# A change to a kernel

A Trainium2 kernel in Tile. Each change is traced through the code before it is run; then its result is given, and at the end why.

## The inputs

From the reference program:

~~~python
D_MODEL = 1024
BATCH = 1
SEQ = 512
DEPTH = 2
HEAD_DIM = 64
ROT_DIM = HEAD_DIM // 4
ROPE_THETA = 500000.0
Q_BLOCK = 128
EPS = 1e-6
NEG = -1e30
PLE_DIM = 256
DA_HEADS = 4
DA_QK = DA_HEADS * 2 * HEAD_DIM
DA_VDIM = 2 * HEAD_DIM
DA_WIDTH = DA_HEADS * DA_VDIM
DSA_HEADS = 8
DSA_WIDTH = DSA_HEADS * HEAD_DIM
IDX_HEADS = 8
IDX_DIM = 64
DSA_TOPK_MAX = 256
NSA_GROUPS = 2
NSA_HPG = 4
NSA_HEADS = NSA_GROUPS * NSA_HPG
NSA_WIDTH = NSA_HEADS * HEAD_DIM
KV_C = NSA_GROUPS * HEAD_DIM
CMP_LEN = 32
CMP_STRIDE = 16
CMP_HIDDEN = 128
SLC_BLOCK = 64
SLC_TOPN_MAX = 16
WINDOW = 512
FORCE_SCORE = 1e4
BRANCH_WIDTH = 512
N_BRANCH = 3
IN_SPLITS = (
    DA_QK, DA_QK, DA_WIDTH, BRANCH_WIDTH,
    DSA_WIDTH, HEAD_DIM, HEAD_DIM, BRANCH_WIDTH,
    IDX_HEADS * IDX_DIM, IDX_DIM, IDX_HEADS,
    NSA_WIDTH, KV_C, KV_C, KV_C, KV_C, KV_C, KV_C,
    BRANCH_WIDTH, NSA_HEADS * 3,
    N_BRANCH * D_MODEL,
)
N_IN = sum(IN_SPLITS)
kernel_name = "hybrid_diff_dsa_nsa_trunk"
def setup_inputs(seed: int = 0) -> dict:
    key = jax.random.key(seed)
    ks = jax.random.split(key, 20)
    def nrm(k, shape, scale):
        return jax.random.normal(k, shape, jnp.float32) * scale
    L, D = DEPTH, D_MODEL
    return {
        "x": nrm(ks[0], (BATCH, SEQ, D), 1.0),
        "p": nrm(ks[1], (DEPTH, BATCH, SEQ, PLE_DIM), 1.0),
        "positions": jnp.broadcast_to(jnp.arange(SEQ, dtype=jnp.int32)[None, :], (BATCH, SEQ)),
        "norm_g": 1.0 + nrm(ks[2], (L, D), 0.02),
        "w_in": nrm(ks[3], (L, D, N_IN), D ** -0.5),
        "diff_lambda": nrm(ks[4], (L, 4, HEAD_DIM), 0.1),
        "diff_subln_g": 1.0 + nrm(ks[5], (L, DA_VDIM), 0.02),
        "cmp_pe_k": nrm(ks[6], (L, CMP_LEN, HEAD_DIM), 0.1),
        "cmp_w1_k": nrm(ks[7], (L, CMP_LEN, HEAD_DIM, CMP_HIDDEN), (CMP_LEN * HEAD_DIM) ** -0.5),
        "cmp_w2_k": nrm(ks[8], (L, CMP_HIDDEN, HEAD_DIM), CMP_HIDDEN ** -0.5),
        "cmp_pe_v": nrm(ks[9], (L, CMP_LEN, HEAD_DIM), 0.1),
        "cmp_w1_v": nrm(ks[10], (L, CMP_LEN, HEAD_DIM, CMP_HIDDEN), (CMP_LEN * HEAD_DIM) ** -0.5),
        "cmp_w2_v": nrm(ks[11], (L, CMP_HIDDEN, HEAD_DIM), CMP_HIDDEN ** -0.5),
        "w_up": nrm(ks[12], (L, N_BRANCH, BRANCH_WIDTH, D), BRANCH_WIDTH ** -0.5),
        "w_out": nrm(ks[13], (L, D, D), D ** -0.5),
        "ple_norm_g": 1.0 + nrm(ks[14], (L, D), 0.02),
        "w_ple": nrm(ks[15], (L, PLE_DIM, D), PLE_DIM ** -0.5),
        "w_ple_gate": nrm(ks[16], (L, D, D), D ** -0.5),
        "final_norm_g": 1.0 + nrm(ks[17], (D,), 0.02),
    }
def setup_inputs(seed=0):
    import zlib
    import numpy as np
    out = dict(_drawn_inputs(seed))
    spreads = {}
    factors = {'norm_g': 3.873,
     'diff_subln_g': 8.0,
     'cmp_pe_k': 8.0,
     'cmp_w1_k': 3.009,
     'cmp_w2_k': 2.949,
     'cmp_pe_v': 5.053,
     'ple_norm_g': 117.28,
     'final_norm_g': 23.841}
    for name, (base, spread) in spreads.items():
        noise = np.random.default_rng([zlib.crc32(name.encode()), seed]).standard_normal(out[name].shape)
        drawn = base * np.exp(spread * noise) if base else spread * noise
        out[name] = __import__('jax').numpy.asarray(drawn.astype(out[name].dtype))
    for name, factor in factors.items():
        out[name] = (out[name] * factor).astype(out[name].dtype)
    return out
~~~

## The kernel

This version passes the check below. Parts that the changes do not touch are left out, as marked.

~~~python
import itertools
import math
import numpy as np
import concourse.bacc as bacc
import concourse.bass as bass
import concourse.tile as tile
from concourse import mybir
from concourse._compat import with_exitstack
from concourse.bass_utils import run_bass_kernel_spmd
F32 = mybir.dt.float32
F32R = mybir.dt.float32r
I32 = mybir.dt.int32
AF = mybir.ActivationFunctionType
ALU = mybir.AluOpType
AX = mybir.AxisListType
L, D, S, P = 2, 1024, 512, 128
KT, NQ = D // P, S // P
EPS = 1e-6
NEG = -1e30
USED = -3e38
NCMP, CW = 31, 32
ROUNDS = 16
NQB = 6
PV_LAG = 3
POOL_OUT = (2, 5)
A_TOPK = (0, 0, 1, 1)
C_TOPK = (0, 0, 1, 1)
NRAW = 4
NWS = 4
NKB = 10
THETA = 500000.0
SPLITS = (
# ... lines 33 to 38 left out
OFF = {}
# ... lines 40 to 43 left out
def _cols(name, lo=0, n=None):
    o, w = OFF[name]
    return np.arange(o + lo, o + lo + (w - lo if n is None else n))
CPERM = np.concatenate([np.arange((g * 4 + t) * 64, (g * 4 + t) * 64 + 64) for t in range(4) for g in range(2)])
# ... lines 48 to 67 left out
FT = _feature_tiles()
UNIT = {k: i for i, k in enumerate(FT)}
# ... lines 70 to 77 left out
NU = len(UNIT)
TOKC = np.concatenate([_cols("i_w"), _cols("c_bg"), _cols("b_v"), _cols("c_vs"), _cols("c_vw")])
NTOK = len(TOKC)
SM = {}
# ... lines 82 to 86 left out
NSM = _o
CO = {}
# ... lines 89 to 92 left out
NCO = _o
SWAP = list(range(8, 16)) + list(range(8)) + list(range(16, 32))
def _parts(value, widths):
    out, rest = [], value
    for bits in widths:
        e = math.floor(math.log2(abs(rest)))
        q = 2.0 ** (e - bits + 1)
        part = math.floor(rest / q) * q
        out.append(float(part))
        rest -= part
    out.append(float(np.float32(rest)))
    return out
class View:
    __slots__ = ("tile", "steps", "cells")
    def __init__(self, tile, steps, cells):
        self.tile, self.steps, self.cells = tile, steps, cells
    @property
    def shape(self):
        return self.cells.shape
    def __getitem__(self, key):
        return View(self.tile, self.steps + (("getitem", key, None),), self.cells[key])
    def rearrange(self, pattern, **sizes):
        return View(self.tile, self.steps + (("rearrange", pattern, sizes),),
                    _rearranged(self.cells, pattern, sizes))
    def bitcast(self, dt):
        return View(self.tile, self.steps + (("bitcast", dt, None),), self.cells)
    def to_broadcast(self, shape):
        return View(self.tile, self.steps + (("broadcast", shape, None),), np.broadcast_to(self.cells, shape))
    def box(self):
        a, b = int(self.cells[(0,) * self.cells.ndim]), int(self.cells[(-1,) * self.cells.ndim])
        w = self.tile.width
        return a // w, b // w, a % w, b % w
    def columns(self):
        n = 1
        for c in self.cells.shape[1:]:
            n *= c
        return n
    def put_down(self):
        x = self.tile.put_down()
        for kind, a, b in self.steps:
            if kind == "getitem":
                x = x[a]
            elif kind == "rearrange":
                x = x.rearrange(a, **b)
            elif kind == "bitcast":
                x = x.bitcast(a)
            else:
                x = x.to_broadcast(a)
        return x
# ... lines 142 to 175 left out
_CELLS = {}
class Plan:
    class Tile:
        __slots__ = ("pool", "shape", "dt", "name", "ring", "uses", "end", "slot", "real", "width",
                     "writes", "reads", "space", "users", "filler")
        def put_down(self):
            if self.real is None:
                if self.space == "dram":
                    self.real = self.pool.tile(list(self.shape), self.dt, name=self.name)
                else:
                    self.real = self.pool.tile(list(self.shape), self.dt, tag="%s%d" % (self.ring, self.slot),
                                               name=self.name, bufs=1)
            return self.real
    class Op:
        __slots__ = ("engines", "call", "args", "kw", "ins", "outs", "us", "after", "left", "next",
                     "ready", "rank", "tiles", "start", "lag", "engine", "seq")
    class Engine:
        def __init__(self, plan, names):
            self.plan, self.names = plan, names
        def __getattr__(self, call):
            return lambda *args, **kw: self.plan.add(self.names, call, args, kw)
    def __init__(self, tc):
        self.nc, self.tc = tc.nc, tc
        self.ops, self.rings, self.size = [], {}, {}
        self.shift = 0
        self.sine = None
    def engine(self, *names):
        return Plan.Engine(self, names)
    def tile(self, pool, shape, dt, name, ring, bufs, space="sbuf"):
# ... lines 205 to 216 left out
        return View(t, (), _CELLS[t.shape])
    def add(self, names, call, args, kw):
        op = Plan.Op()
        op.engines, op.call, op.args, op.kw = names, call, args, kw
# ... lines 221 to 225 left out
        op.outs = [x for x in outs if isinstance(x, View)]
        op.ins = [x for x in list(args[1:]) + list(kw.values())
                  if isinstance(x, View) and not any(x is o for o in outs[1:])]
        op.seq = len(self.ops)
        op.rank = op.seq + self.shift
        op.next, op.ready, op.start = [], 0.0, None
        op.after = set()
        op.us, op.lag = self.cost(names[0], op)
        for x in op.ins:
            box = x.box()
            for b, w in x.tile.writes:
                if self.meet(b, box):
                    op.after.add(w)
        for x in op.outs:
            box, t = x.box(), x.tile
            for line in (t.writes, t.reads):
                for b, w in line:
                    if self.meet(b, box):
                        op.after.add(w)
        for x in op.ins:
            x.tile.reads.append((x.box(), op))
        for x in op.outs:
            box, t = x.box(), x.tile
            t.writes = [(b, w) for b, w in t.writes if not self.within(b, box)] + [(box, op)]
            t.reads = [(b, w) for b, w in t.reads if not self.within(b, box) or w is op]
        func = next((a for a in args if isinstance(a, AF)), None)
        if func == AF.Sin:
            self.sine = op
        elif func in (AF.Exp, AF.Tanh) and self.sine is not None:
            op.after.add(self.sine)
        if names[0] == "tensor":
            t = op.outs[0].tile
            if t.filler is not None:
                op.after.add(t.filler)
            t.filler = op
        op.after.discard(op)
        op.tiles = {id(x.tile): x.tile for x in op.ins + op.outs}
        op.left = len(op.after)
        for t in op.tiles.values():
            t.uses += 1
            if t.space != "dram":
                t.users.append(op)
                op.left += 1
        for a in op.after:
            a.next.append(op)
        self.ops.append(op)
        return op
    @staticmethod
    def meet(a, b):
        return a[0] <= b[1] and b[0] <= a[1] and a[2] <= b[3] and b[2] <= a[3]
    @staticmethod
    def within(a, b):
        return b[0] <= a[0] and a[1] <= b[1] and b[2] <= a[2] and a[3] <= b[3]
    def cost(self, engine, op):
        if op.call == "dma_start":
            return 0.65, 2.4
        n = max(x.columns() for x in op.ins + op.outs)
        psum = any(x.tile.space == "psum" for x in op.ins + op.outs)
        if engine == "tensor":
            if op.call == "transpose":
                return 0.109, 0.25
            n = op.outs[0].columns()
            if op.ins[0].tile.dt == F32R:
                return max(0.112, 0.0135 + 0.000418 * n), 0.25
            return 2 * max(0.112, 0.0135 + n / 1200.0), 0.25
        if engine == "vector":
            us = 0.15 + n / 960.0
            if n >= 128 and not psum and len(op.ins) > 1:
                us *= 1.25
            if op.call == "tensor_tensor_reduce":
                us += 0.08
            if op.call == "match_replace":
                us += 0.08
            return us, 0.08
        if engine == "scalar":
            if op.call == "copy":
                us = 0.16 + 0.00084 * n + (0.0 if psum else 0.03)
            else:
                us = 0.30 + 0.00080 * n
            if op.kw.get("accum_out") is not None:
                us += 0.19
            return us, 0.08
        if op.call == "tensor_tensor":
            return 0.08 + 0.00248 * n, 0.08
        return 0.1 + 0.00115 * n, 0.08
    def put_down(self):
        names = ("tensor", "vector", "scalar", "gpsimd", "sync")
        free = dict.fromkeys(names, 0.0)
        can = {e: [] for e in names}
        slots = {r: [(0.0, k) for k in range(self.size[r])] for r in self.rings}
        line = {r: list(t) for r, t in self.rings.items()}
        def enter(op):
            if op.left == 0:
                for e in op.engines:
                    can[e].append(op)
        def give(ring):
            while line[ring] and slots[ring]:
                t = line[ring].pop(0)
                at, t.slot = min(slots[ring])
                slots[ring].remove((at, t.slot))
                for op in t.users:
                    op.ready = max(op.ready, at)
                    op.left -= 1
                    enter(op)
        for r in line:
            give(r)
        done = 0
        while done < len(self.ops):
            best = None
            for e in names:
                pick = None
                for op in can[e]:
                    at = max(free[e], op.ready)
                    if pick is None or (at, op.rank) < (pick[0], pick[1].rank):
                        pick = (at, op)
                if pick and (best is None or pick[0] < best[0]):
                    best = (pick[0], e, pick[1])
            if best is None:
                raise RuntimeError("the plan is stuck")
            at, e, op = best
            us, lag = (op.us, op.lag) if e == op.engines[0] else self.cost(e, op)
            op.engine, op.start = e, at
            free[e] = at + us
            for x in op.engines:
                can[x].remove(op)
            done += 1
            end = at + us + lag
            for o in op.next:
                o.ready = max(o.ready, at + us if o.engines == (e,) and op.call != "dma_start" else end)
                o.left -= 1
                enter(o)
            for t in op.tiles.values():
                t.uses -= 1
                t.end = max(t.end, end)
                if t.uses == 0 and t.space != "dram":
                    slots[t.ring].append((t.end, t.slot))
                    give(t.ring)
        E = mybir.EngineType
        with self.tc.manual_schedule(engines={E.PE, E.DVE, E.Activation, E.Pool, E.SP}):
            for op in sorted(self.ops, key=lambda o: (o.start, o.seq)):
                real = [a.put_down() if isinstance(a, View) else a for a in op.args]
                kw = {k: a.put_down() if isinstance(a, View) else a for k, a in op.kw.items()}
                getattr(getattr(self.nc, op.engine), op.call)(*real, **kw)
@with_exitstack
def trunk_kernel(ctx, tc, xT, pT, pos, freq, W, WK, small, con, out):
    nc = tc.nc
    plan = Plan(tc)
    V, G, A, T, SY = [plan.engine(e) for e in ("vector", "gpsimd", "scalar", "tensor", "sync")]
    VG = plan.engine("gpsimd", "vector")
    PS = bass.MemoryType.PSUM
    Q_LO, ROPE_ADD, BR_LO = G, V, V
    cp = ctx.enter_context(tc.tile_pool(name="cp", bufs=1))
    lp = ctx.enter_context(tc.tile_pool(name="lp", bufs=1))
    bp = ctx.enter_context(tc.tile_pool(name="bp", bufs=8))
    wp = ctx.enter_context(tc.tile_pool(name="wp", bufs=2))
    sp = ctx.enter_context(tc.tile_pool(name="sp", bufs=4))
    pp = ctx.enter_context(tc.tile_pool(name="pp", bufs=3, space=PS))
    dp = ctx.enter_context(tc.tile_pool(name="dp", bufs=1, space=bass.MemoryType.DRAM))
    uid = [0]
    def nm(s):
        uid[0] += 1
        return "%s_%d" % (s, uid[0])
    def sb(tag, shape=(P, S), dt=F32, pool=None, bufs=None):
        bufs = bufs or {id(bp): 8, id(wp): 2}.get(id(pool), 4)
        return plan.tile(pool or sp, shape, dt, nm(tag), tag, bufs)
    def ps(tag, bufs):
        return plan.tile(pp, (P, S), F32, nm(tag), tag, bufs, "psum")
    def const(name, shape, dt=F32):
        return plan.tile(cp, shape, dt, nm(name), name, 1)
    def dram(name):
        return plan.tile(dp, (P, S), F32, nm(name), name, 1, "dram")
    def mm_ps():
        return ps("mm", 3)
    def at_ps():
        return ps("at", 5)
    sc_ps = tr_ps = pv_ps = at_ps
    def tmp(dt=F32):
        return sb("t", dt=dt, bufs=5)
    def f(t):
        return t.bitcast(F32)
    posi = const("posi", [P, NQ], I32)
    A.dma_start(posi, pos)
    inv = const("inv", [P, 8], F32)
    A.dma_start(inv, freq)
    consts = const("consts", [P, NCO], F32)
    ident = consts[:, CO["ident"][0] : CO["ident"][1]]
    mask = consts[:, CO["mask"][0] : CO["mask"][1]]
    cmask = consts[:, CO["cmask"][0] : CO["cmask"][1]]
    valid = consts[:, CO["valid"][0] : CO["valid"][1]]
    ones = const("ones", [P, P], F32)
    V.memset(ones, 1.0)
    def rsqrt(y, v, n):
        h = sb("ni", (P, n), I32, bufs=2)
        t = sb("nt", (P, n), bufs=2)
        V.tensor_scalar(h, v.bitcast(I32), 1, None, ALU.logical_shift_right)
        V.tensor_scalar(y.bitcast(I32), h, -1.0, 1597463007.0, ALU.mult, ALU.add)
        for _ in range(3):
            V.tensor_tensor(t, y, y, ALU.mult)
            V.scalar_tensor_tensor(t, t, -0.5, v, ALU.mult, ALU.mult)
            V.scalar_tensor_tensor(y, t, 1.5, y, ALU.add, ALU.mult)
    def square(sums, x):
        sq = tmp()
        A.activation(sq, x, AF.Square)
        sums["n"] = sums.get("n", 0) + 1
        if 1 < sums["n"] < KT:
            before = sums.get("acc", sums.get("last"))
            if "acc" not in sums:
                sums["acc"] = sb("g", bufs=3)
            V.tensor_tensor(sums["acc"], before, sq, ALU.add)
        sums["last"] = sq
    def rms_stats(sums):
        pst = tr_ps()
        for b in range(NQ):
            c = slice(b * P, (b + 1) * P)
            T.matmul(pst[:, b : b + 1], sums["acc"][:, c], ones[:, 0:1], start=True, stop=False)
            T.matmul(pst[:, b : b + 1], sums["last"][:, c], ones[:, 0:1], start=False, stop=True)
        ms = sb("ms", (P, NQ), bufs=2)
        V.tensor_scalar(ms, pst[:, 0:NQ], 1.0 / D, EPS, ALU.mult, ALU.add)
        rstd = sb("rstd", (P, NQ), bufs=2)
        rsqrt(rstd, ms, NQ)
        prb = tr_ps()
        dg = tmp()
        for b in range(NQ):
            V.tensor_scalar(dg[:, b * P : (b + 1) * P], ident, rstd[:, b : b + 1], None, ALU.mult)
        T.matmul(prb, ones, dg, start=True, stop=True)
        R = sb("R", bufs=1)
        A.copy(R, prb)
        return rstd, R, prb
    def load_raw(src):
        raw = sb("raw", (P, S), pool=wp, bufs=NRAW)
        SY.dma_start(raw[:, : src.shape[1]], src)
        return raw
    def weights(src, n):
        his, los = [], []
        step = S // n * n
        for c in range(0, src.shape[1], step):
            w = min(step, src.shape[1] - c)
            raw = load_raw(src[:, c : c + w])
            hi = sb("whi", (P, S), F32R, pool=wp, bufs=NWS)
            lo = sb("wlo", (P, S), F32R, pool=wp, bufs=NWS)
            A.copy(hi[:, :w], raw[:, :w])
            VG.tensor_tensor(lo[:, :w], raw[:, :w], f(hi)[:, :w], ALU.subtract)
            his += [hi[:, k : k + n] for k in range(0, w, n)]
            los += [lo[:, k : k + n] for k in range(0, w, n)]
# ... lines 470 to 473 left out
    MAGIC = 12582912.0
    PI = 3.1415925
# ... lines 476 to 479 left out
    def angles():
# ... lines 481 to 483 left out
        for period, widths in ((2 * math.pi * 4096, (7,) * 7), (2 * math.pi, (12, 12))):
# ... lines 485 to 487 left out
            for part in _parts(period, widths):
                V.scalar_tensor_tensor(ang, kk, -part, ang, ALU.mult, ALU.add)
        V.tensor_scalar(ang, ang, PI, -PI, ALU.min, ALU.max)
        A.activation(sin8, ang, AF.Sin)
        V.tensor_scalar(kk, ang, -1.0, None, ALU.mult)
        V.tensor_tensor(kk, kk, ang, ALU.max)
        V.tensor_scalar(kk, kk, -1.0, math.pi / 2, ALU.mult, ALU.add)
        A.activation(cos8, kk, AF.Sin)
# ... lines 496 to 517 left out
    sums = {}
    for l in range(L):
        sm = plan.tile(lp, (P, NSM), F32, nm("small"), "small", 1)
        A.dma_start(sm, small[l])
        def par(name, a=0, n=None):
            s0, s1 = SM[name]
            return sm[:, s0 + a : (s1 if n is None else s0 + a + n)]
        have = {}
# ... lines 526 to 540 left out
        def scaled_split(xs, gname):
            his, los = [], []
            for d in range(KT):
                hi = sb("HI", dt=F32R, pool=bp)
                lo = sb("LO", dt=F32R, pool=bp)
                g = par(gname, d, 1)
                A.activation(hi, xs[d], AF.Copy, scale=g)
                V.scalar_tensor_tensor(lo, xs[d], g, f(hi), ALU.mult, ALU.subtract)
                his.append(hi)
                los.append(lo)
            return his, los
        HI, LO = scaled_split(xs, "ng")
        if l == 0:
            angles()
        def tok_product(pieces, n, evac, banks):
            banks = [bank() for bank in banks]
            for q in range(4):
                hi, lo = weights(pieces[q], n)
                for b in range(NQ):
                    c = slice(b * P, (b + 1) * P)
                    for k in range(2):
                        kt = 2 * q + k
                        T.matmul(banks[b][:, :n], HI[kt][:, c], hi[k], start=kt == 0, stop=False)
                        T.matmul(banks[b][:, :n], LO[kt][:, c], hi[k], start=False, stop=False)
                        T.matmul(banks[b][:, :n], HI[kt][:, c], lo[k], start=False, stop=kt == KT - 1)
                        yield 3 * n / 2400.0
            for b in range(NQ):
                evac(b, banks[b])
        def statistics():
            if l == 0:
                for t in xs:
                    square(sums, t)
            rstd, R, _ = rms_stats(sums)
            if l == 0:
                Cr, Sr = rope_tables(R)
            else:
                Cr, Sr = sb("cosb", bufs=1), sb("sinb", bufs=1)
                for t, b in ((Cr, base[0]), (Sr, base[1])):
                    A.dma_start(t, b)
                    V.tensor_tensor(t, t, R, ALU.mult)
            rhalf = sb("rhalf", (P, NQ), bufs=1)
            V.tensor_scalar(rhalf, rstd, 0.5, None, ALU.mult)
            have.update(rstd=rstd, R=R, Cr=Cr, Sr=Sr, rhalf=rhalf)
        iw = sb("iw", (P, NQ, 8), bufs=1)
        gate = sb("gate", (P, NQ, 24), bufs=1)
        BV = [sb("BV%d" % b, (P, 3, 64), F32R, bufs=1) for b in range(NQ)]
        VS = [sb("VS%d" % b, (P, 4, 64), F32R, bufs=1) for b in range(NQ)]
        VW = [sb("VW%d" % b, (P, 4, 64), F32R, bufs=1) for b in range(NQ)]
        def evac_tok(b, bank):
            r, rhalf = have["rstd"][:, b : b + 1], have["rhalf"]
            V.tensor_scalar(iw[:, b, :], bank[:, 0:8], r, 8.0 ** -0.5 * 64.0 ** -0.5, ALU.mult, ALU.mult)
            A.activation(gate[:, b, :], bank[:, 8:32], AF.Tanh, scale=rhalf[:, b : b + 1])
            A.activation(BV[b][:, 0, :], bank[:, 32:96], AF.Copy, scale=r)
            V.tensor_copy(BV[b][:, 2, :], f(BV[b])[:, 0, :])
            V.scalar_tensor_tensor(BV[b][:, 1, :], bank[:, 32:96], r, f(BV[b])[:, 0, :], ALU.mult, ALU.subtract)
            for dst, c in ((VS[b], 96), (VW[b], 224)):
                src = bank[:, c : c + 128].rearrange("p (g d) -> p g d", g=2)
                A.activation(dst[:, 0:4:3, :], src, AF.Copy, scale=r)
                V.scalar_tensor_tensor(dst[:, 1:3, :], src, r, f(dst)[:, 0:4:3, :], ALU.mult, ALU.subtract)
        def product(dst, wh, wl, xh, xl):
            n = len(wh)
            for k in range(n):
                T.matmul(dst, wh[k], xh[k], start=k == 0, stop=False)
                T.matmul(dst, wh[k], xl[k], start=False, stop=False)
                T.matmul(dst, wl[k], xh[k], start=False, stop=k == n - 1)
                yield 0.65
        def proj(key, xh=None, xl=None):
            hi, lo = have.pop("w", None) or weights(W[l, UNIT[key]], P)
            p = mm_ps()
            yield from product(p, hi, lo, xh or HI, xl or LO)
            return p
        def result(gen):
            while True:
                try:
                    next(gen)
                except StopIteration as e:
                    return e.value
        def rope(p):
            z, sh = tmp(), tmp()
            V.stream_shuffle(sh, p, SWAP)
            V.tensor_tensor(z, p, Cr, ALU.mult)
            G.tensor_tensor(sh, sh, Sr, ALU.mult)
            ROPE_ADD.tensor_tensor(z, z, sh, ALU.add)
            return z
        def split(z, tag, bufs, scale=1.0, eng=V):
            hi, lo = sb(tag, dt=F32R, bufs=bufs), sb(tag, dt=F32R, bufs=bufs)
            if scale == 1.0:
                A.copy(hi, z)
                eng.tensor_tensor(lo, z, f(hi), ALU.subtract)
            else:
                A.activation(hi, z, AF.Copy, scale=scale)
                V.scalar_tensor_tensor(lo, z, scale, f(hi), ALU.mult, ALU.subtract)
            return hi, lo
        def stacks(z):
            e, o = sb("Q", dt=F32R, bufs=NQB), sb("Q", dt=F32R, bufs=NQB)
            A.copy(e[0:64], z[0:64])
            A.copy(o[64:128], z[64:128])
            Q_LO.tensor_tensor(e[64:128], z[0:64], f(e)[0:64], ALU.subtract)
            Q_LO.tensor_tensor(o[0:64], z[64:128], f(o)[64:128], ALU.subtract)
            return e, o
        def dup(z, r, scale):
            h, w = sb("K", dt=F32R, bufs=NKB), sb("K", dt=F32R, bufs=NKB)
            a, b = (slice(0, 64), slice(64, 128)) if r == 0 else (slice(64, 128), slice(0, 64))
            A.activation(h[a], z[a], AF.Copy, scale=scale)
            A.activation(h[b], z[a], AF.Copy, scale=scale)
            V.scalar_tensor_tensor(w[a], z[a], scale, f(h)[a], ALU.mult, ALU.subtract)
            G.tensor_scalar(w[b], f(w)[a], 1.0, 0.0, ALU.mult, ALU.add)
            return h, w
        def qk(dst, q, k, i):
            n = P * (i + 1)
            c = slice(i * P, (i + 1) * P)
            T.matmul(dst[:, :n], q[:, c], k[0][:, :n], start=True, stop=False)
            T.matmul(dst[:, :n], q[:, c], k[1][:, :n], start=False, stop=True)
        POFF = [0, 128, 384, 768]
        QK_US = [0.22, 0.22, 0.33, 0.44]
        TR_US = [0.44, 0.33, 0.22, 0.11]
        def causal(i):
            return mask[:, 384 - i * P : 512]
        def softmax_parts(pt, i, sc, m, st):
            n = P * (i + 1)
            blk = pt[:, POFF[i] : POFF[i] + n]
            mn = sb("mx", (P, 1), bufs=8)
            V.tensor_tensor_reduce(blk, sc[:, :n], m, 1.0, -NEG, ALU.add, ALU.min, mn)
            A.activation(blk, blk, AF.Exp, bias=mn, scale=-1.0, accum_out=st[:, i : i + 1])
        def fold(o, pvb, r):
            a, b = (slice(0, 64), slice(64, 128)) if r == 0 else (slice(64, 128), slice(0, 64))
            t = tmp()
            A.copy(t[a], pvb[b])
            V.tensor_tensor(o[a], pvb[a], t[a], ALU.add)
        def branch_tile(o):
            h, w = sb("BRh", dt=F32R, bufs=5), sb("BRl", dt=F32R, bufs=5)
            A.copy(h, o)
            BR_LO.tensor_tensor(w, o, f(h), ALU.subtract)
            return h, w
        first = [result(proj(key)) for key in (("IKBK", 0), ("IQ", 0))]
        statistics()
        rstd, R, Cr, Sr = (have[k] for k in ("rstd", "R", "Cr", "Sr"))
        lam_init = 0.8 - 0.6 * math.exp(-0.3 * l)
        lpr = sb("dg", (P, P), bufs=1)
# ... lines 680 to 688 left out
        V.tensor_scalar(sub, par("sub"), 1.0 - lam_init, None, ALU.mult)
        def silu_gate(key):
            p = yield from proj(key)
            z, th = tmp(), tmp()
            V.tensor_tensor(z, p, R, ALU.mult)
            A.activation(th, z, AF.Tanh, scale=0.5)
            g = sb("g", bufs=3)
            V.scalar_tensor_tensor(g, th, 1.0, z, ALU.add, ALU.mult)
            have[key] = g
        def stacked(key):
            p = yield from proj(key)
            have[key] = stacks(rope(p))
        def keys(key, one, two):
            p = yield from proj(key)
            z = rope(p)
            have[one] = dup(z, 0, -0.125)
            have[two] = dup(z, 1, -0.125)
        def c_query(t):
# ... lines 707 to 729 left out
            have["pc", t] = pc
        def compressed(key, pe):
            p = yield from proj((key, 0))
            kv = tmp()
            V.tensor_tensor(kv, p, R, ALU.mult)
            bl = sb("P", (P, 1280), bufs=3)
# ... lines 736 to 744 left out
            have[key, 0] = blv
        def compressed2(key, unit):
            blv = have[key, 0]
            ph = mm_ps()
# ... lines 749 to 764 left out
            V.tensor_tensor(x3[:, :n], x3[:, :n], hd[:, :n], ALU.mult)
            have[key, 1] = x3
        def compressed_k():
            hk = have["KC", 1]
            pk = mm_ps()
            T.matmul(pk[:, : 2 * NCMP], par("w2k"), hk[:, : 2 * NCMP], start=True, stop=True)
            KCb = sb("KCb", (P, 64), bufs=1)
            G.memset(KCb, 0.0)
            for g in range(2):
                rows = slice(64 * g, 64 * g + 64)
                V.tensor_copy(KCb[rows, g * CW : g * CW + NCMP], pk[rows, g * NCMP : (g + 1) * NCMP])
            have["KCb"] = KCb
            yield 0.3
        def compressed_v():
# ... lines 779 to 783 left out
            pvc = mm_ps()
            T.matmul(pvc[:, 0:64], hr.rearrange("p s n -> p (s n)"), par("w2v"), start=True, stop=True)
            VCz = sb("VCz", (P, 2, 2, 64), F32R, bufs=1)
            G.tensor_scalar(VCz.rearrange("p s a d -> p s (a d)"), ones[:, None, :].to_broadcast([P, 2, P]),
                            0.0, None, ALU.mult)
            for u in range(4):
                g, rows = u % 2, slice(CW * u, CW * u + CW)
                hi, lo = (0, 1) if g == 0 else (1, 0)
                A.copy(VCz[rows, g, hi, :], pvc[rows, 0:64])
                V.tensor_tensor(VCz[rows, g, lo, :], pvc[rows, 0:64], f(VCz)[rows, g, hi, :], ALU.subtract)
# ... lines 794 to 797 left out
        def merge(n, d):
            p = yield from proj(("M%d" % n, d))
            th = tmp()
            V.tensor_tensor(th, p, R, ALU.mult)
            A.activation(th, th, AF.Tanh, scale=0.5)
            if ("raw", d) in have:
                del have["raw", d]
                V.scalar_tensor_tensor(y[d], th, 1.0, y[d], ALU.add, ALU.mult)
            else:
                ths[n, d] = th
        def rise(n, d2):
            hi, lo = weights(W[l, UNIT["UP%d" % n, d2]], P)
            br = [have["BR%d" % n, t] for t in range(4)]
            for dd in range(2):
                d = 2 * d2 + dd
                p = mm_ps()
                yield from product(p, hi[4 * dd : 4 * dd + 4], lo[4 * dd : 4 * dd + 4],
                                   [b[0] for b in br], [b[1] for b in br])
                if d not in y:
                    y[d] = sb("X", pool=bp)
                    A.copy(y[d], p)
                    have["raw", d] = True
                else:
                    th = ths.pop((n, d))
                    V.scalar_tensor_tensor(th, th, 1.0, p, ALU.add, ALU.mult)
                    G.tensor_tensor(y[d], y[d], th, ALU.add)
        def merge_up(n, d2):
            yield from merge(n, 2 * d2)
            yield from merge(n, 2 * d2 + 1)
            yield from rise(n, d2)
        acc = sb("acc", (P, 1152), bufs=1)
        AOFF = [None, 0, 256, 640]
        def index_scores(t):
            for r in range(2):
                h = 2 * t + r
                for i in range(1, NQ):
                    n = P * (i + 1)
                    sc = sc_ps()
                    qk(sc, have["IQ", t][r], have["IK"], i)
                    rl = tmp()
                    A.activation(rl[:, :n], sc[:, :n], AF.Relu)
                    a = acc[:, AOFF[i] : AOFF[i] + n]
                    V.scalar_tensor_tensor(a, rl[:, :n], iw[:, i, h : h + 1], causal(i) if h == 0 else a,
                                           ALU.mult, ALU.subtract if h == 0 else ALU.add)
                    yield QK_US[i]
        selm = [acc[:, AOFF[i] : AOFF[i] + P * (i + 1)] for i in range(1, NQ)]
        def topk():
            for _ in range(ROUNDS):
                for a in selm:
                    m8 = sb("m8", (P, 8), bufs=3)
                    V.max(m8, a)
                    V.match_replace(a, m8, a, USED)
                    yield
            for a in selm:
                V.tensor_scalar(a, a, -2e38, -NEG, ALU.is_gt, ALU.mult)
                yield
        chain = topk()
        def background(n):
            plan.shift = 400
            for _ in range(n):
                next(chain, None)
            plan.shift = 0
        tails = []
        def finish():
            for _ in range(len(tails)):
                yield from tails.pop(0)()
        def attend_a(h):
            pts, sts = [], []
            for c in range(2):
                pt = sb("P", (P, 1280), bufs=3)
# ... lines 868 to 875 left out
                sts.append(st)
                yield from finish()
            rr, cf = sb("rr", (P, 2, NQ), bufs=2), sb("cf", (P, NQ), bufs=2)
            V.reciprocal(rr[:, 0, :], sts[0])
# ... lines 880 to 886 left out
            def weigh_a():
                po = pv_ps()
                ss = sb("ss", (P, NQ), bufs=2)
                held = []
                def put():
                    i, at = held.pop(0)
                    for j in range(i + 1):
                        T.matmul(po[:, i * P : (i + 1) * P], at[:, j * P : (j + 1) * P],
                                 AV[j][:, h * P : (h + 1) * P], start=j == 0, stop=j == i)
                    return 0.22 * (i + 1)
                for i in range(NQ):
                    n = P * (i + 1)
                    tr = tr_ps()
                    for j in range(i + 1):
                        c = POFF[i] + j * P
                        T.transpose(tr[:, j * P : (j + 1) * P], pts[0][:, c : c + P], ident)
                    at = sb("PTh", bufs=3)
                    A.copy(at[:, :n], tr[:, :n])
                    held.append((i, at))
                    yield 0.11 * (i + 1)
                    if len(held) > PV_LAG:
                        yield put()
                while held:
                    yield put()
                on = sb("o", bufs=2)
                for i in range(NQ):
                    A.activation(on[:, i * P : (i + 1) * P], po[:, i * P : (i + 1) * P], AF.Copy,
                                 scale=rr[:, 0, i : i + 1])
                    junk = sb("dg", (P, P), bufs=1)
                    A.activation(junk, on[:, i * P : (i + 1) * P], AF.Square, accum_out=ss[:, i : i + 1])
                V.tensor_scalar(ss, ss, 1.0 / P, EPS, ALU.mult, ALU.add)
                rs = sb("rs", (P, NQ), bufs=2)
                rsqrt(rs, ss, NQ)
                for i in range(NQ):
                    c = slice(i * P, (i + 1) * P)
                    A.activation(on[:, c], on[:, c], AF.Copy, scale=rs[:, i : i + 1])
                def turn():
                    tr = tr_ps()
                    for i in range(NQ):
                        c = slice(i * P, (i + 1) * P)
                        T.transpose(tr[:, c], on[:, c], ident)
                    V.scalar_tensor_tensor(on, tr, sub, have["AG", h], ALU.mult, ALU.mult)
                    have["BR0", h] = branch_tile(on)
                    yield 0.5
                tails.append(turn)
            tails.append(weigh_a)
        def softmax(q, k, masks, factor):
            pt = sb("P", (P, 1280), bufs=3)
            st = sb("st", (P, NQ), bufs=4)
            rc = sb("rc", (P, NQ), bufs=4)
            for i in range(NQ):
                sc = sc_ps()
                qk(sc, q, k, i)
                softmax_parts(pt, i, sc, masks[i], st)
                if masks is masks_c:
                    background(C_TOPK[i])
                yield QK_US[i]
            V.reciprocal(rc, st)
            if factor is not None:
                V.tensor_tensor(rc, rc, factor, ALU.mult)
            for i in range(NQ):
                blk = pt[:, POFF[i] : POFF[i] + P * (i + 1)]
                A.activation(blk, blk, AF.Copy, scale=rc[:, i : i + 1])
            return pt
        def weigh(pt, vt, pvb, first, last):
            held = []
            def put():
                j, c, h, w = held.pop(0)
                T.matmul(pvb[:, c], vt[j], h[:, c], start=first and j == 0, stop=False)
                T.matmul(pvb[:, c], vt[j], w[:, c], start=False, stop=last and j == NQ - 1)
                return 2 * TR_US[j]
            for j in range(NQ):
# ... lines 959 to 966 left out
                yield TR_US[j]
                if len(held) > PV_LAG:
                    yield put()
            while held:
                yield put()
        def attend(heads, gate_key, br_key):
            o = sb("o", bufs=2)
            flat = []
            for r, (maps, before) in enumerate(heads):
                box = {}
                for m, mp in enumerate(maps):
                    flat.append((r, box, mp, m == 0, m == len(maps) - 1, before))
            def weigh_one(pt, r, box, mp, first, last, before):
                if first:
                    box["pv"] = pv_ps()
                    if before is not None:
                        before(box["pv"])
                yield from weigh(pt, mp[4], box["pv"], first and before is None, last)
                if last:
                    fold(o, box["pv"], r)
            def close():
                G.tensor_tensor(o, o, have[gate_key], ALU.mult)
                have[br_key] = branch_tile(o)
            for r, box, mp, first, last, before in flat:
                pt = yield from softmax(*mp[:4])
                yield from finish()
                def tail(a=(pt, r, box, mp, first, last, before), final=(r == 1 and last)):
                    yield from weigh_one(*a)
                    if final:
                        close()
                tails.append(tail)
        gv = gate.rearrange("p i (h k) -> p i h k", k=3)
        masks_c = [causal(i) for i in range(NQ)]
        masks_b = [causal(0)] + selm
        def vtile(X, r):
            return [X[j][:, r : r + 2, :].rearrange("p a d -> p (a d)") for j in range(NQ)]
        def attend_b(t):
            heads = [([(have["BQ", t][r], have["BK"], masks_b, None, vtile(BV, r))], None) for r in range(2)]
            yield from attend(heads, ("BG", t), ("BR1", t))
        def attend_c(t):
# ... lines 1007 to 1015 left out
            for g in range(2):
                def before(pvb, g=g):
                    vz = have["VCz"][:, g].rearrange("p a d -> p (a d)")
                    T.matmul(pvb, vz, ch, start=True, stop=False)
                q = have["CQ", t][g]
                head = g * 4 + t
                heads.append(([(q, have["KS", g], masks_c, gv[:, :, head, 1], vtile(VS, 2 * g)),
                               (q, have["KW", g], masks_c, gv[:, :, head, 2], vtile(VW, 2 * g))], before))
            yield from attend(heads, ("CG", t), ("BR2", t))
        def run(*gens):
            for g in gens:
                for _ in g:
                    pass
        def weave(att, att_us, dense, dense_us):
            gens = [att, itertools.chain(*dense)]
            done, total, live = [0.0, 0.0], [att_us, dense_us], [True, True]
            while any(live):
                k = 0 if live[0] and (not live[1] or done[0] / total[0] <= done[1] / total[1]) else 1
                try:
                    done[k] += next(gens[k])
                except StopIteration:
                    live[k] = False
        U = 5.2
        z = rope(first[0])
# ... lines 1040 to 1044 left out
        AV = [sb("X", pool=bp) for _ in range(NQ)]
# ... lines 1046 to 1061 left out
        def gate_c(t):
            return silu_gate(("CG", t))
        def query_b(t):
            return stacked(("BQ", t))
        def gate_b(t):
            return silu_gate(("BG", t))
# ... lines 1068 to 1072 left out
        for _ in chain:
# ... lines 1074 to 1082 left out
        YH, YL = [], []
# ... lines 1084 to 1089 left out
        xs, sums = [], {}
# ... lines 1091 to 1097 left out
        PH, PL = [], []
# ... lines 1099 to 1113 left out
        GH, GL = scaled_split(xs, "pg")
# ... lines 1115 to 1125 left out
    _, R, prb = rms_stats(sums)
# ... lines 1127 to 1136 left out
def _tiles(m):
    k, n = m.shape
    return m.reshape(k // P, P, n // P, P).transpose(2, 1, 0, 3).reshape(n // P, P, k)
def _arrange(x, p, positions, norm_g, w_in, diff_lambda, diff_subln_g,
             cmp_pe_k, cmp_w1_k, cmp_w2_k, cmp_pe_v, cmp_w1_v, cmp_w2_v,
             w_up, w_out, ple_norm_g, w_ple, w_ple_gate, final_norm_g):
    W = np.empty((L, NU, P, 1024), np.float32)
    WK = np.empty((L, 4, P, 2 * NTOK), np.float32)
    small = np.empty((L, P, NSM), np.float32)
    for l in range(L):
        for key, c in FT.items():
# ... lines 1148 to 1171 left out
        def put(name, v):
            small[l, :, SM[name][0] : SM[name][1]] = v
# ... lines 1174 to 1184 left out
    def putc(name, v):
        con[:, CO[name][0] : CO[name][1]] = v
# ... lines 1187 to 1206 left out
def kernel(**inputs):
    arrays = _arrange(**{k: np.asarray(v) for k, v in inputs.items()})
    nc = bacc.Bacc("TRN2", target_bir_lowering=False, num_devices=1)
    aps = [nc.dram_tensor(k, v.shape, mybir.dt.from_np(v.dtype), kind="ExternalInput").ap() for k, v in arrays.items()]
    out = nc.dram_tensor("out", (KT, P, S), F32, kind="ExternalOutput").ap()
    with tile.TileContext(nc) as tc:
        trunk_kernel(tc, *aps, out)
    r = run_bass_kernel_spmd(nc, [arrays], core_ids=[0])
    o = np.asarray(r.results[0]["out"]).reshape(D, S)
    return np.ascontiguousarray(o.T).reshape(1, S, D)
~~~

## The check

Each version is built for the chip and then run in the instruction-level simulator with its race detector on. The run must end, and the outputs must be finite and agree with the reference within bounds. A version can fail by a data race, a semaphore race, a deadlock, NaN or inf, wrong values, a read of memory that it has not written, or a refusal by the build. The simulator fills memory that was never written with NaN and refuses most reads of bytes that still belong to an earlier tile. Tile gives a tile its slot at its first write; tiles of one tag take their slots in the order in which the code first writes them, while other ready work may be reordered; a deadlock over slots is found when the kernel is built.

## Change 1, to the kernel above

~~~diff
--- before.py
+++ after.py
@@ -283,31 +283,35 @@
         psum = any(x.tile.space == "psum" for x in op.ins + op.outs)
         if engine == "tensor":
             if op.call == "transpose":
-                return 0.109, 0.25
+                return 0.109, 0.21
             n = op.outs[0].columns()
             if op.ins[0].tile.dt == F32R:
-                return max(0.112, 0.0135 + 0.000418 * n), 0.25
-            return 2 * max(0.112, 0.0135 + n / 1200.0), 0.25
+                return max(0.112, 0.0135 + 0.000418 * n), 0.21
+            return 2 * max(0.112, 0.0135 + n / 1200.0), 0.21
         if engine == "vector":
             us = 0.15 + n / 960.0
-            if n >= 128 and not psum and len(op.ins) > 1:
-                us *= 1.25
-            if op.call == "tensor_tensor_reduce":
+            if n <= 64 and not psum:
+                us += 0.12
+            elif not psum and op.call == "tensor_tensor":
+                us *= 1.38
+            elif not psum and op.call == "scalar_tensor_tensor":
+                us *= 1.3
+            if op.call in ("tensor_tensor_reduce", "match_replace"):
                 us += 0.08
-            if op.call == "match_replace":
-                us += 0.08
-            return us, 0.08
+            return us, 0.06
         if engine == "scalar":
             if op.call == "copy":
                 us = 0.16 + 0.00084 * n + (0.0 if psum else 0.03)
+            elif any(isinstance(op.kw.get(k), View) for k in ("scale", "bias")):
+                us = 0.30 + 0.00080 * n
             else:
-                us = 0.30 + 0.00080 * n
+                us = 0.22 + 0.00080 * n
             if op.kw.get("accum_out") is not None:
                 us += 0.19
-            return us, 0.08
+            return us, 0.06
         if op.call == "tensor_tensor":
-            return 0.08 + 0.00248 * n, 0.08
-        return 0.1 + 0.00115 * n, 0.08
+            return 0.08 + 0.00248 * n, 0.06
+        return 0.1 + 0.00115 * n, 0.06
     def put_down(self):
         names = ("tensor", "vector", "scalar", "gpsimd", "sync")
         free = dict.fromkeys(names, 0.0)
@@ -327,6 +331,9 @@
                     op.ready = max(op.ready, at)
                     op.left -= 1
                     enter(op)
+        def finish(e, op):
+            at = max(free[e], op.ready) + self.cost(e, op)[0] + (0.8 if e == "vector" else 0.0)
+            return at + sum(o.us for o in can[e] if o.rank < op.rank and len(o.engines) == 1 and o.ready <= at)
         for r in line:
             give(r)
         done = 0
@@ -336,6 +343,10 @@
                 pick = None
                 for op in can[e]:
                     at = max(free[e], op.ready)
+                    if len(op.engines) > 1 and pick is not None and (pick[0], pick[1].rank) < (at, op.rank):
+                        continue
+                    if len(op.engines) > 1 and e != min(op.engines, key=lambda x: finish(x, op)):
+                        continue
                     if pick is None or (at, op.rank) < (pick[0], pick[1].rank):
                         pick = (at, op)
                 if pick and (best is None or pick[0] < best[0]):
@@ -372,8 +383,8 @@
     plan = Plan(tc)
     V, G, A, T, SY = [plan.engine(e) for e in ("vector", "gpsimd", "scalar", "tensor", "sync")]
     VG = plan.engine("gpsimd", "vector")
+    Q_LO, ROPE_ADD, BR_LO = G, VG, VG
     PS = bass.MemoryType.PSUM
-    Q_LO, ROPE_ADD, BR_LO = G, V, V
     cp = ctx.enter_context(tc.tile_pool(name="cp", bufs=1))
     lp = ctx.enter_context(tc.tile_pool(name="lp", bufs=1))
     bp = ctx.enter_context(tc.tile_pool(name="bp", bufs=8))
@@ -414,15 +425,21 @@
     valid = consts[:, CO["valid"][0] : CO["valid"][1]]
     ones = const("ones", [P, P], F32)
     V.memset(ones, 1.0)
-    def rsqrt(y, v, n):
+    def rsqrt(y, v, n, off=False):
         h = sb("ni", (P, n), I32, bufs=2)
         t = sb("nt", (P, n), bufs=2)
         V.tensor_scalar(h, v.bitcast(I32), 1, None, ALU.logical_shift_right)
         V.tensor_scalar(y.bitcast(I32), h, -1.0, 1597463007.0, ALU.mult, ALU.add)
         for _ in range(3):
-            V.tensor_tensor(t, y, y, ALU.mult)
-            V.scalar_tensor_tensor(t, t, -0.5, v, ALU.mult, ALU.mult)
-            V.scalar_tensor_tensor(y, t, 1.5, y, ALU.add, ALU.mult)
+            if off:
+                G.tensor_tensor(t, y, y, ALU.mult)
+                G.tensor_tensor(t, t, v, ALU.mult)
+                G.tensor_scalar(t, t, -0.5, 1.5, ALU.mult, ALU.add)
+                G.tensor_tensor(y, t, y, ALU.mult)
+            else:
+                V.tensor_tensor(t, y, y, ALU.mult)
+                V.scalar_tensor_tensor(t, t, -0.5, v, ALU.mult, ALU.mult)
+                V.scalar_tensor_tensor(y, t, 1.5, y, ALU.add, ALU.mult)
     def square(sums, x):
         sq = tmp()
         A.activation(sq, x, AF.Square)
@@ -431,7 +448,7 @@
             before = sums.get("acc", sums.get("last"))
             if "acc" not in sums:
                 sums["acc"] = sb("g", bufs=3)
-            V.tensor_tensor(sums["acc"], before, sq, ALU.add)
+            VG.tensor_tensor(sums["acc"], before, sq, ALU.add)
         sums["last"] = sq
     def rms_stats(sums):
         pst = tr_ps()
@@ -619,7 +636,7 @@
             z, sh = tmp(), tmp()
             V.stream_shuffle(sh, p, SWAP)
             V.tensor_tensor(z, p, Cr, ALU.mult)
-            G.tensor_tensor(sh, sh, Sr, ALU.mult)
+            VG.tensor_tensor(sh, sh, Sr, ALU.mult)
             ROPE_ADD.tensor_tensor(z, z, sh, ALU.add)
             return z
         def split(z, tag, bufs, scale=1.0, eng=V):
@@ -820,7 +837,7 @@
                 else:
                     th = ths.pop((n, d))
                     V.scalar_tensor_tensor(th, th, 1.0, p, ALU.add, ALU.mult)
-                    G.tensor_tensor(y[d], y[d], th, ALU.add)
+                    VG.tensor_tensor(y[d], y[d], th, ALU.add)
         def merge_up(n, d2):
             yield from merge(n, 2 * d2)
             yield from merge(n, 2 * d2 + 1)
@@ -916,7 +933,7 @@
                     A.activation(junk, on[:, i * P : (i + 1) * P], AF.Square, accum_out=ss[:, i : i + 1])
                 V.tensor_scalar(ss, ss, 1.0 / P, EPS, ALU.mult, ALU.add)
                 rs = sb("rs", (P, NQ), bufs=2)
-                rsqrt(rs, ss, NQ)
+                rsqrt(rs, ss, NQ, True)
                 for i in range(NQ):
                     c = slice(i * P, (i + 1) * P)
                     A.activation(on[:, c], on[:, c], AF.Copy, scale=rs[:, i : i + 1])
@@ -985,7 +1002,7 @@
                 if last:
                     fold(o, box["pv"], r)
             def close():
-                G.tensor_tensor(o, o, have[gate_key], ALU.mult)
+                VG.tensor_tensor(o, o, have[gate_key], ALU.mult)
                 have[br_key] = branch_tile(o)
             for r, box, mp, first, last, before in flat:
                 pt = yield from softmax(*mp[:4])
~~~

### Trace

1. The hunks in order:
   - `cost`: the lag constants (0.25 to 0.21, 0.08 to 0.06) and the modelled `us` on vector and scalar change. No buffer is touched.
   - Plan `put_down`: a local `finish(e, op)` is added.
   - Plan `put_down`, pick loop: two `continue` lines for ops that list more than one engine.
   - `Q_LO, ROPE_ADD, BR_LO = G, VG, VG` replaces `G, V, V`.
   - `rsqrt(..., off=False)`: a GpSimd form on `t` (ring "nt", [128, 4]), `y` and `v`.
   - `square`: the `sums["acc"]` add (ring "g") goes to `VG`.
   - `rope`: `sh * Sr` goes from `G` to `VG`.
   - `rise`: `y[d] += th` goes from `G` to `VG`.
   - `weigh_a`: `rsqrt(rs, ss, NQ, True)`.
   - `close`: `o * gate` goes from `G` to `VG`.
   No tag, shape, buffer count, PSUM tile or DMA changes.

2. `cost` runs in `add` as `op.us, op.lag = self.cost(names[0], op)`. The new test `isinstance(op.kw.get(k), View)` uses the global class `View`, and `op.kw` is set earlier in `add`. Each branch returns a pair. A vector `tensor_tensor` of 512 columns in SBUF gives (0.15 + 0.533) * 1.38 = 0.943 us. A width of 4 gives 0.15 + 0.004 + 0.12 = 0.274 us. All results are positive.

3. Do wrong model times remove an order? `add` builds `op.after` from boxes, not times. In `put_down` a successor gets `o.ready = max(o.ready, at + us ...)` or `end`, so its start lies strictly after the producer's start. The ops are then issued with `sorted(self.ops, key=lambda o: (o.start, o.seq))`, hence every consumer is issued after its producer whatever the numbers are. The model chooses order and engine; the wait itself is generated by Tile from the tile accesses of the issued instructions.

4. `finish` reads `free`, `can` and `self.cost`. `free` and `can` are set at the head of `put_down`, before any call. `finish` is first called in the pick loop. The kernel's own generator `finish` lives in `trunk_kernel`, another scope. `o.us` exists for every op in `can`.

5. Can the two skips leave a ready op unpicked on both engines until `best is None`? Take one ready op X with engines ("gpsimd", "vector"), nothing else ready. On vector `pick` is None, so the first skip is off. If `min` over `finish` gives gpsimd, the second skip takes X off vector. `free`, `can` and X are unchanged until the gpsimd pass, where the same `min` names gpsimd and X is picked. With a tie, `min` returns "gpsimd" on both passes. In the other case X is skipped on its favoured engine by the first test, which requires `pick is not None`; that engine then has a candidate. Either way `best` is set. A middle trip with several VG ops behaves alike: the favoured engine of each either takes it or holds a better pick. On the last trip one op remains and is taken.

6. Can the slot allocation stick under the new order? `give` pops tiles from `line[ring]` in creation order, and a slot comes back when `t.uses` reaches 0. Choosing another ready op first takes no slot from a tile, since tiles hold slots before their users run. The set of ops that can finally run therefore depends on the dependency graph and the ring order only. Are these altered? The `off` branch has four ops per round where three stood, on the same `t`, `y`, `v`; no tile is added, and these ops wait only for earlier ops. The three rounds go from 9 to 12 ops. The extra use is counted by `t.uses += 1`. Thus the plan finishes as before the change.

7. Real slots: each tile uses `tag="%s%d" % (self.ring, self.slot)` with `bufs=1`. A later owner's users get `op.ready = max(op.ready, at)`, where `at` is the old owner's `t.end`, at or above the start of every old user plus its duration. First writes are thus issued after all uses of the old owner. All engine queues are slices of one total order in which each wait points backwards, which excludes a cycle.

8. GpSimd legality, `rope`: `V.stream_shuffle(sh, p, SWAP)` and `V.tensor_tensor(z, p, Cr, ALU.mult)` read the PSUM tile `p` and stay on V. The moved `z + sh` and the movable `sh * Sr` have only `tmp()` and table tiles, all SBUF. The Trainium skill's PSUM page says GpSimd cannot touch PSUM; no such operand occurs here.

9. `branch_tile`: does `BR_LO` meet PSUM through `o`? In `turn`, `on` is `sb("o")`, and the PSUM `tr` is read by `V.scalar_tensor_tensor(on, tr, sub, ...)` first. In `attend`, `o` is `sb("o")`, filled by `fold` on V. Output `w` is F32R; `VG.tensor_tensor(lo[:, :w], ...)` in `weights` already subtracts into an F32R tile with the same operand dtypes on GpSimd.

10. `rise`: `V.scalar_tensor_tensor(th, th, 1.0, p, ...)` keeps the PSUM read on V; `y[d]` is ring "X" in SBUF, and `th` a `tmp()`. `close`: `o` and `have[gate_key]`, the latter `sb("g")`. `square`: `before` and `sq` are SBUF. A vector version of any of these has two SBUF inputs starting at partition 0, hence one quadrant; the different-quadrant hang condition of the Trainium skill's VectorE page is not met by them.

11. `rsqrt` with `off`: `V.tensor_scalar(y.bitcast(I32), h, ...)` writes the seed and GpSimd reads `y` as F32. The bitcast view has the same cells, so `meet` finds the write, and Tile must add a cross-engine wait on the same tile. Does the value change? Old: t = ((y*y) * -0.5) * v, then (t + 1.5) * y. New: (y*y)*v, then times -0.5 plus 1.5, then times y. Scaling by -0.5 is exact for ordinary magnitudes, so the results agree to rounding. `v` is `ss` after `/P + EPS`, hence positive, and is still live.

12. The `G.tensor_scalar(t, t, -0.5, 1.5, ALU.mult, ALU.add)` form matches `G.tensor_scalar(w[b], f(w)[a], 1.0, 0.0, ALU.mult, ALU.add)` in `dup`: two immediates, SBUF. All four new ops touch full partitions, so each Q7 core reads only its own 16 partitions. The cross-core stale read in the Trainium skill's GPSIMD page needs a different core's partitions. Next comes `A.activation(on[:, c], ..., scale=rs[:, i : i + 1])`, a cross-engine read of a tile Tile tracks.

13. Could a new schedule bring two engines to one PSUM bank at once? PSUM users keep their engines (T, V, A), and each PSUM tile is [128, 512] fp32, one bank. Eight banks are used by "mm" 3 plus "at" 5, as before. Tile's bank tracking serializes two engines on the same tensor. The hidden parts (`attend_a`, `compressed`, `c_query` among them) are partly left out; nothing in their left-out lines is changed by the diff, though they may call `rope`, whose operands step 8 covers.

14. Weighing: no fault was found. The riskiest new access is GpSimd's read of `y` straight after V wrote it through an I32 bitcast in `rsqrt`; it is closed by `op.after` through `meet` for issue order and by Tile's tracking for the wait. Second is the skip rule, closed by the same `min` being computed on both passes. A residual chance lies in schedule-dependent behaviour of unseen lines. The forecast is a pass.

Verdict before the run: it passes the check (chance of passing: 91 in 100).

### Result

The version passed the check.

## Why change 1 passed

A near version was refused by the build:

~~~text
AssertionError: tensor_scalar on nc.gpsimd: op0=pow and op1=bypass must each be one of bypass, add, subtract, mult, max, min, is_equal, is_gt, is_ge, is_le, is_lt, the Pool engine's TENSOR_SCALAR op set (neuron-cc: NCC_IXCG966 "Instruction engine check failed (Pool)"; a bit-vector op pair is a Vector-engine-only form there, NCC_IBIR766). not_equal and the bit-vector ops run on nc.vector.tensor_scalar; divide, pow, mod and abs_max on neither engine's tensor_scalar
  line 1217, in kernel: trunk_kernel(tc, *aps, out)
  line 1140, in trunk_kernel: plan.put_down()
  line 379, in put_down: getattr(getattr(self.nc, op.engine), op.call)(*real, **kw)
~~~

From that version to this one:

~~~diff
--- before.py
+++ after.py
@@ -426,6 +426,19 @@
     ones = const("ones", [P, P], F32)
     V.memset(ones, 1.0)
-    def rsqrt(y, v):
-        G.tensor_scalar(y, v, -0.5, None, ALU.pow)
+    def rsqrt(y, v, n, off=False):
+        h = sb("ni", (P, n), I32, bufs=2)
+        t = sb("nt", (P, n), bufs=2)
+        V.tensor_scalar(h, v.bitcast(I32), 1, None, ALU.logical_shift_right)
+        V.tensor_scalar(y.bitcast(I32), h, -1.0, 1597463007.0, ALU.mult, ALU.add)
+        for _ in range(3):
+            if off:
+                G.tensor_tensor(t, y, y, ALU.mult)
+                G.tensor_tensor(t, t, v, ALU.mult)
+                G.tensor_scalar(t, t, -0.5, 1.5, ALU.mult, ALU.add)
+                G.tensor_tensor(y, t, y, ALU.mult)
+            else:
+                V.tensor_tensor(t, y, y, ALU.mult)
+                V.scalar_tensor_tensor(t, t, -0.5, v, ALU.mult, ALU.mult)
+                V.scalar_tensor_tensor(y, t, 1.5, y, ALU.add, ALU.mult)
     def square(sums, x):
         sq = tmp()
@@ -447,5 +460,5 @@
         V.tensor_scalar(ms, pst[:, 0:NQ], 1.0 / D, EPS, ALU.mult, ALU.add)
         rstd = sb("rstd", (P, NQ), bufs=2)
-        rsqrt(rstd, ms)
+        rsqrt(rstd, ms, NQ)
         prb = tr_ps()
         dg = tmp()
@@ -919,7 +932,7 @@
                     junk = sb("dg", (P, P), bufs=1)
                     A.activation(junk, on[:, i * P : (i + 1) * P], AF.Square, accum_out=ss[:, i : i + 1])
-                G.tensor_scalar(ss, ss, 1.0 / P, EPS, ALU.mult, ALU.add)
+                V.tensor_scalar(ss, ss, 1.0 / P, EPS, ALU.mult, ALU.add)
                 rs = sb("rs", (P, NQ), bufs=2)
-                rsqrt(rs, ss)
+                rsqrt(rs, ss, NQ, True)
                 for i in range(NQ):
                     c = slice(i * P, (i + 1) * P)
~~~

The easiest break was operation legality on the Pool engine. The `off` branch of `rsqrt` moves Newton rounds to GpSimd, and its one `tensor_scalar` there is `G.tensor_scalar(t, t, -0.5, 1.5, ALU.mult, ALU.add)`. Both ops are in the set that the message lists for Pool; the other three ops of a round are `G.tensor_tensor` with `ALU.mult`. The shift and the integer seed stay on Vector: `V.tensor_scalar(h, v.bitcast(I32), 1, None, ALU.logical_shift_right)`. The message calls bit-vector pairs a Vector-only form there.

The near version shows what this avoids. Its whole `rsqrt` was `G.tensor_scalar(y, v, -0.5, None, ALU.pow)`, refused with `op0=pow and op1=bypass`, in `plan.put_down()`. By the message, `pow` runs on neither engine's `tensor_scalar`, so moving that line to V would not have helped. Which of the two callers met the check first is not named; likely the one in `rms_stats`. The near version's `G.tensor_scalar(ss, ss, 1.0 / P, EPS, ALU.mult, ALU.add)` in `weigh_a` uses listed ops, so the message does not blame it.

The deciding rule comes from the message. The PSUM rule, from a skill page, holds too: the printed moved adds and products read SBUF tiles, while `stream_shuffle` and the other printed reads of `p` stay on V or A.

The trace in hindsight. The forecast was right. Step 12 decided it, by matching the `ALU.mult, ALU.add` form to the passing line in `dup`; steps 8 to 10 closed PSUM. Step 14 ranked the read of `y` as the riskiest access, whereas the near run failed on the Pool op set. Recounted: 9 to 12 ops, 0.943 us, 0.274 us, 3 plus 5 banks.

Step 8 rests on left-out `rope_tables` for `Sr` in layer 0, though the old `G.tensor_tensor(sh, sh, Sr, ALU.mult)` already read it on GpSimd. Step 13 guesses that hidden parts "may call `rope`". The pass settles these operands for the builder, and that the planner does not stick; behaviour on a chip is not run.

To carry over. When arithmetic moves to GpSimd, check each `tensor_scalar` op pair against the Pool engine's op set, and keep shifts and other bit-vector forms on Vector; `pow` is legal on neither engine's `tensor_scalar`.
